# A change to a kernel

A Trainium2 kernel in raw Bass. Each change is traced through the code before it is run; then its result is given, and at the end why.

## The inputs

From the reference program:

~~~python
D_MODEL = 1024
BATCH = 1
SEQ = 256
DEPTH = 2
HEAD_DIM = 64
MIX_WIDTH = D_MODEL
DIFF_WIDTH = MIX_WIDTH // 2
MOBA_WIDTH = MIX_WIDTH - DIFF_WIDTH
DIFF_HEADS = DIFF_WIDTH // (2 * HEAD_DIM)
DIFF_V_DIM = 2 * HEAD_DIM
MOBA_HEADS = MOBA_WIDTH // HEAD_DIM
PROJ_WIDTH = 3 * DIFF_WIDTH + 3 * MOBA_WIDTH
N_BIAS_HEADS = DIFF_HEADS + MOBA_HEADS
D_FF = ((8 * D_MODEL // 3 + 127) // 128) * 128
CONV_WIDTH = 3
DIFF_Q_BLOCK = 128
MOBA_BLOCK = 256
MOBA_TOPK = 3
MOBA_Q_CHUNK = 64
REL_BUCKETS = 32
REL_MAX_EXACT = REL_BUCKETS // 2
REL_MAX_DISTANCE = 1024
NORM_EPS = 1e-6
GRID_W = 64
CTX_LEN = 256
MIX_WIDTH_2 = D_MODEL
A_HEADS = MIX_WIDTH_2 // (2 * HEAD_DIM)
A_WIDTH = A_HEADS * HEAD_DIM
DECAY_LORA = 64
ICLR_LORA = 64
GATE_LORA = 128
B_HEADS = MIX_WIDTH_2 // (2 * HEAD_DIM)
B_KV_HEADS = 2
WINDOW = 128
BLOCK = 128
C_HEADS = MIX_WIDTH_2 // (2 * HEAD_DIM)
NA_KH = 8
NA_KW = 16
NA_QC = 16
NA_KC = 32
D_HEADS = MIX_WIDTH_2 // (2 * HEAD_DIM)
D_KV_HEADS = 2
def setup_inputs(seed=0):
    out = dict(first_inputs(seed))
    for name, value in second_inputs(seed + 1).items():
        if name != "x":
            out[name + "_2"] = value
    return out
def setup_inputs(seed=0):
    import zlib
    import numpy as np
    out = dict(_drawn_inputs(seed))
    spreads = {}
    factors = {'ln_attn_g': 3.881,
     'qk_norm_g': 5.699,
     'diff_subln_g': 6.801,
     'ln_ffn_g': 4.736,
     'conv_b': 4.69,
     'g_post_mix_2': 13.652,
     'g_pre_ff_2': 11.17,
     'g_post_ff_2': 16.459,
     'a_w2_2': 22.273,
     'a_a0_2': 6.065,
     'a_gn_w_2': 24.531,
     'a_gn_b_2': 56.944,
     'b_sink_2': 45.798,
     'c_rpb_2': 10.391,
     'd_q_gain_2': 8.0,
     'd_k_gain_2': 8.0,
     'a_k_k_2': 2.757,
     'a_r_k_2': 4.145}
    for name, (base, spread) in spreads.items():
        noise = np.random.default_rng([zlib.crc32(name.encode()), seed]).standard_normal(out[name].shape)
        drawn = base * np.exp(spread * noise) if base else spread * noise
        out[name] = __import__('jax').numpy.asarray(drawn.astype(out[name].dtype))
    for name, factor in factors.items():
        out[name] = (out[name] * factor).astype(out[name].dtype)
    return out
~~~

## The kernel

This version passes the check below. Parts that the changes do not touch are left out, as marked.

~~~python
import math
from contextlib import ExitStack
import numpy as np
import concourse.bass as bass
from concourse import mybir
F32 = mybir.dt.float32
U8 = mybir.dt.uint8
R32 = mybir.dt.float32r
ALU = mybir.AluOpType
ACT = mybir.ActivationFunctionType
AX_X = mybir.AxisListType.X
P = 128
D = 1024
KT = D // P
SEQ = 256
TT = SEQ // P
# ... lines 17 to 35 left out
NCH = 2 * SEQ // CH
# ... lines 37 to 39 left out
HIGH = 3
# ... lines 41 to 47 left out
def constants():
    f = np.float32
    keep, first = {}, {}
# ... lines 51 to 79 left out
    keep["near"] = tile(in_window)
# ... lines 81 to 93 left out
FIRST, FIRST_AT = packed(constants()[1])
# ... lines 95 to 105 left out
def first_and_second_block(nc, I, consts, out):
    with ExitStack() as ctx:
# ... lines 108 to 133 left out
        half = sb("half", [P, 4 * NCH])
# ... lines 135 to 176 left out
        acc_at, tr_at, sc_at = {}, {}, {}
        fills = [0, 0, 0]
        def stage(key, acc=0, tr=0, sc=0):
            acc_at[key], tr_at[key], sc_at[key] = fills
            fills[0] += acc
            fills[1] += tr
            fills[2] += sc
        acc_full, tr_full, sc_full = sem("acc_full"), sem("tr_full"), sem("sc_full")
# ... lines 185 to 187 left out
        POOLS = {"acc": (banks, acc_full, acc_drained), "tr": (trs, tr_full, tr_drained), "sc": (scs, sc_full, sc_drained)}
        def bank(pool, f):
            return POOLS[pool][0][f % len(POOLS[pool][0])]
        def claim(pe, pool, f):
            b, _, drained = POOLS[pool]
            if f >= len(b):
                pe.wait_ge(drained[f % len(b)], f // len(b))
            return b[f % len(b)]
        def filled(eng, pool, f):
            b, full, _ = POOLS[pool]
            eng.wait_ge(full, f + 1)
            return b[f % len(b)]
        def drain(pool, f):
            _, _, drained = POOLS[pool]
            return drained[f % len(drained)]
        def wait_drained(eng, pool, f):
            _, _, drained = POOLS[pool]
            eng.wait_ge(drained[f % len(drained)], f // len(drained) + 1)
        chunks = []
        release = []
        chunk_at = {}
# ... lines 209 to 211 left out
        def r32(v):
            row = arena.shape[1]
            p0, at = v.offset // row, v.offset % row
            last = at + sum(step * (n - 1) for step, n in list(v.ap)[1:])
# ... lines 216 to 219 left out
        def plan_tok(key, w, kts, f0, blocks, pieces=None):
# ... lines 221 to 223 left out
            for c, tts in enumerate(blocks):
                f0 += len(tts)
                order = pieces or range(0, kts, 4)
# ... lines 227 to 284 left out
        def ahead_act(act, g):
            g = min(g, chunk_at["out2_0"] - 1) if held[0] else g
            while splits["high"] < len(split_chunks) and split_chunks[splits["high"]] <= g:
                n = splits["high"]
                c = split_chunks[n]
                wait_landed(act, c)
                if n >= HIGH:
                    act.wait_ge(*release[split_chunks[n - HIGH]])
                act.activation(r32(high_slot(c)[:, 0:size(c)]), raw_slot(c)[:, 0:size(c)], ACT.Copy).then_inc(high_made, 1)
                splits["high"] += 1
        def ahead_dve(dve, g):
            g = min(g, chunk_at["out2_0"] - 1) if held[1] else g
            while splits["low"] < len(split_chunks) and split_chunks[splits["low"]] <= g:
                n = splits["low"]
                c = split_chunks[n]
                dve.wait_ge(high_made, n + 1)
                w = raw_slot(c)[:, 0:size(c)]
                dve.tensor_tensor(r32(w), w, r32(high_slot(c)[:, 0:size(c)]), ALU.subtract).then_inc(split_made, 1)
                splits["low"] += 1
        def parts(pe, g):
            pe.wait_ge(split_made, split_no[g] + 1)
            return shaped(high_slot(g), g), shaped(raw_slot(g), g)
        def both(pair, cut):
            return tuple(r32(cut(x)) for x in pair)
        def mm3(pe, ps, a, b, first, last):
            (ah, al), (bh, bl) = a, b
            pe.matmul(ps, ah, bh, start=first, stop=False)
            pe.matmul(ps, ah, bl, start=False, stop=False)
            return pe.matmul(ps, al, bh, start=False, stop=last)
        LAT = [0, 1]
        ALL = [0, 1, 2, 3]
# ... lines 316 to 322 stand in the diff
        def pairs(ncols):
            return [(c, min(c + 256, ncols)) for c in range(0, ncols, 256)]
        for l in range(DEPTH):
            plan_norm(("attn", l))
# ... lines 327 to 378 left out
        plan_norm(("ff", 0, 0))
        EIGHTHS, ET = 8, FT2 // 8
        def plan_ff1(e):
            stage(("ff1", e), acc=ET)
            plan_feat(("ff1", e), I["w_ff1_2"][0][:, e * ET * P:(e + 1) * ET * P], pairs(ET * P), pair_fills(("ff1", e), ET))
# ... lines 384 to 397 stand in the diff
        plan_feat("proj1", I["w_in_odd_2"][0][:, 0:512], pairs(512), [f + 6, f + 8])
        plan_tok("proj1_d", I["w_in_odd_2"][0][:, 1536:2304], KT, f + 8, [LATS, ALL])
        plan_tok("proj1_v", I["w_in_odd_2"][0][:, 1024:1536], KT, f + 14, [ALL])
        stage("attC", acc=16, tr=16, sc=8)
# ... lines 402 to 434 left out
        first = r0.take(FIRST.shape[1])
# ... lines 436 to 460 left out
        def norm_turned(eng, key, tt):
            pool, f = norm_fill(key, tt, 1)
            eng.wait_ge(POOLS[pool][1], f + 1)
        def norm_square(act, norm, tt):
            key, src, ready, gain, shift, dst = norm
            n = norm_tile(key, tt)
            ready(act, tt)
            act.activation(dst[0][:, :, tt * P:(tt + 1) * P], src[:, tt, :].rearrange("p (a b) -> p a b", b=P), ACT.Square,
                           scale=D ** -0.5, accum_out=norm_ms[:, n:n + 1]).then_inc(norm_summed, 1)
        def norm_pool(pool, key, tts=range(TT)):
            for tt in tts:
                n = norm_tile(key, tt)
                pool.wait_ge(norm_summed, n + 1)
                pool.tensor_scalar(norm_ms[:, n:n + 1], norm_ms[:, n:n + 1], EPS, None, ALU.add).then_inc(norm_mean, 1)
                pool.wait_ge(norm_mean, n + 1)
                pool.tensor_tensor(norm_rs[:, n:n + 1], norm_ms[:, n:n + 1], half[:, 0:1], ALU.pow).then_inc(norm_rstd, 1)
        def norm_scale(dve, norm, tt):
            key, src, ready, gain, shift, dst = norm
            n = norm_tile(key, tt)
            ready(dve, tt)
            if norm_n[key]:
                before = [k for k in norm_n if norm_n[k] == norm_n[key] - 1][0]
                norm_turned(dve, before, tt)
            dve.wait_ge(norm_rstd, n + 1)
            dve.tensor_scalar(xn[:, tt, :], src[:, tt, :], norm_rs[:, n:n + 1], None, ALU.mult).then_inc(norm_xn, 1)
        def norm_turn(pe, key, tt):
            pe.wait_ge(norm_xn, norm_tile(key, tt) + 1)
            for half in range(2):
                pool, f = norm_fill(key, tt, half)
                ps = claim(pe, pool, f)
                for k in range(4):
                    kt = 4 * half + k
                    ins = pe.transpose(ps[:, k * P:(k + 1) * P], xn[:, tt, kt * P:(kt + 1) * P], ident)
                ins.then_inc(POOLS[pool][1], 1)
        def norm_quarter(norm, tt, half):
            key, src, ready, gain, shift, dst = norm
            hi, lo = (v[:, 4 * half:4 * half + 4, tt * P:(tt + 1) * P] for v in dst)
            cols = [(4 * half + k, slice(k * P, (k + 1) * P)) for k in range(4)]
            return norm_fill(key, tt, half), hi, lo, cols
        def norm_high(act, norm, tt):
            key, src, ready, gain, shift, dst = norm
            if shift:
                f, hi, lo, cols = norm_quarter(norm, tt, 1)
# ... lines 504 to 507 left out
            for half in range(2):
                f, hi, lo, cols = norm_quarter(norm, tt, half)
# ... lines 510 to 517 left out
        def norm_low(dve, norm, tt, half):
            key, src, ready, gain, shift, dst = norm
            f, hi, lo, cols = norm_quarter(norm, tt, half)
            if shift and half == 0:
                ps = filled(dve, *f)
                for k, (kt, c) in enumerate(cols):
                    ins = dve.tensor_scalar(lo[:, k, :], ps[:, c], gain(kt), shift(kt), ALU.mult, ALU.add)
                ins.then_inc(drain(*f), 1)
            dve.wait_ge(norm_high_set, 2 * norm_tile(key, tt) + half + 1)
            if shift:
                wait_drained(dve, *f)
                dve.tensor_tensor(r32(lo), lo, r32(hi), ALU.subtract).then_inc(mod_norm_done, 1)
            else:
                for k, (kt, c) in enumerate(cols):
                    ins = dve.scalar_tensor_tensor(r32(lo[:, k, :]), bank(*f)[:, c], gain(kt), r32(hi[:, k, :]), ALU.mult, ALU.subtract)
                ins.then_inc(drain(*f), 1)
        def norm_dve(dve, *norms, scaled=0):
            for n, norm in enumerate(norms):
                if n >= scaled:
                    norm_scale(dve, norm, 0)
                early = not norm[4] and norm[0] not in TWO_POOLS
                if early:
                    norm_low(dve, norm, 0, 0)
                if n >= scaled:
                    norm_scale(dve, norm, 1)
                for tt in range(TT):
                    for half in range(2):
                        if not early or tt or half:
                            norm_low(dve, norm, tt, half)
        def norm_ready(pe, key, tt, half):
            if key[0] in ("mix", "ff"):
                first_mod = min(n for k, n in norm_n.items() if k[0] in ("mix", "ff"))
                pe.wait_ge(mod_norm_done, 4 * (norm_n[key] - first_mod) + 2 * tt + half + 1)
            else:
                wait_drained(pe, *norm_fill(key, tt, half))
        def tok_gemm(pe, key, f, kts, blocks, lhsT, ready=None, before=None, pieces=None):
            g = chunk_at[key]
            order = pieces or range(0, kts, 4)
            for b, tts in enumerate(blocks):
                for k0 in order:
# ... lines 558 to 561 left out
                    for n, tt in enumerate(tts):
# ... lines 563 to 568 left out
                        if k0 == order[-1]:
                            ins.then_inc(acc_full, 1)
# ... lines 571 to 574 left out
        def tok_walk(eng, ahead, key, kts, blocks, evacuate=None, last=True):
            g = chunk_at[key]
            for b in range(blocks):
                n = -(-kts // 4)
                for i in range(n - 1):
                    ahead(eng, g + i + HIGH)
                if evacuate:
                    evacuate(b)
                if last or b + 1 < blocks:
                    ahead(eng, g + n - 1 + HIGH)
                g += n
# ... lines 586 to 593 stand in the diff
                        if i == 0 and kt % 4 == 0:
                            for tt in range(TT):
                                norm_ready(pe, norm(s), tt, kt // 4)
                        ins = mm3(pe, ps[:, cols], both(w, lambda v: v[:, kt, (i % 2) * P:(i % 2 + 1) * P]),
                                  both(uT, lambda v: v[:, kt, cols]), kt == 0, kt == KT - 1)
                    if not s:
                        ins.then_inc(acc_full, 1)
        def feat_gemm(pe, key, f, n, rhs, start=0):
            for i in range(start, n):
# ... lines 603 to 609 left out
                ins.then_inc(acc_full, 1)
# ... lines 611 to 613 left out
        class Attention:
# ... lines 615 to 647 left out
            def scores(self, pe, u):
                for m, f in enumerate(self.banks_of(u)):
                    ps = claim(pe, "acc", f)
                    pe.matmul(ps[:, 0:self.width(u)], self.q(u, m), self.k(u, m), start=True, stop=True).then_inc(acc_full, 1)
            def turn(self, pe, u):
                pe.wait_ge(att_comb, self.base + u + 1)
                b = self.blocks(u)
                for i, f in enumerate(self.tr[u]):
# ... lines 656 to 658 left out
                    ins.then_inc(tr_full, 1)
# ... lines 660 to 704 left out
            def combine(self, dve, u):
# ... lines 706 to 712 left out
                if self.diff(u):
                    link(dve, ins)
                    mix = self.mix[:, u:u + 1]
# ... lines 716 to 744 left out
            def exps(self, act, u):
                w = self.width(u)
                act.wait_ge(att_max, self.base + u + 1)
                if u >= 2:
                    act.wait_ge(tr_full, self.tr[u - 2][-1] + 1)
# ... lines 750 to 807 left out
        def setup_sync_dma(sp):
# ... lines 809 to 811 left out
            sp.dma_start(first[:, :], consts[1]).then_inc(first_landed, 16)
# ... lines 813 to 822 left out
        def setup_pool(pool):
# ... lines 824 to 826 left out
            pool.memset(half[:, :], -0.5).then_inc(half_set, 1)
            pool.wait_ge(half_set, 1)
        def setup_pe(pe):
            pe.wait_ge(ident_landed, 16)
            pe.wait_ge(params_landed, 16 * len(PARAM_GROUPS[0]))
            pe.transpose(claim(pe, "tr", tr_at["params"])[:, 0:P], prow[:, 0, :], ident).then_inc(tr_full, 1)
        LATER_FILLS = [range(1, 4), range(4, len(PARAM_GROUPS))]
        def later_params_pe(pe):
            pe.wait_ge(later_params_landed, 16 * sum(len(group) for group in PARAM_GROUPS[1:]))
            for i, groups in enumerate(LATER_FILLS):
# ... lines 837 to 839 left out
                ins.then_inc(tr_full, 1)
        def setup_bias_pe(pe):
# ... lines 842 to 844 left out
            pe.matmul(claim(pe, "sc", f)[:, 0:10], ones[0:1, :], lprod[0:1, 0:10], start=True, stop=True).then_inc(sc_full, 1)
# ... lines 846 to 849 left out
        def t5_pe(pe):
            pe.wait_ge(t5_landed, 16)
            for i in range(N_BIAS // 2):
                ps = claim(pe, "acc", acc_at["t5_rows"] + i)
                pe.matmul(ps[:, :], first_const("flip"), hankel[:, 2 * i:2 * i + 2, :], start=True, stop=True).then_inc(acc_full, 1)
# ... lines 855 to 881 left out
            dve.tensor_scalar(neg_sink[:, :], bcast[:, 2:10], -1.0, None, ALU.mult).then_inc(drain("sc", sc_at["bcast"]), 1)
            f = sc_at["t5"]
            dve.tensor_copy(t5_vec[0:N_BIAS, :], filled(dve, "sc", f)[0:N_BIAS, 0:384]).then_inc(drain("sc", f), 1)
# ... lines 885 to 919 left out
        def ada_turn(pe, att, i):
# ... lines 921 to 924 left out
            ins.then_inc(tr_full, 1)
# ... lines 926 to 931 left out
        def ada_gains(dve, att, l):
            wait_drained(dve, "tr", att.ada_tr[att.ada.index(N_ADA * (l + 1) - 1)])
# ... lines 934 to 943 left out
        def qkv_pe(pe, l):
            norm = ("attn", l)
            g = chunk_at[("qkv", l)]
            for cb in range(6):
                f = acc_at[("qkv", l)] + 2 * cb
                if cb == 0 and l:
                    order = [(k0, tt) for tt in range(TT) for k0 in (0, 4)]
                else:
                    order = [(k0, tt) for k0 in (0, 4) for tt in range(TT)]
                for n, (k0, tt) in enumerate(order):
# ... lines 954 to 960 left out
                    if k0:
                        ins.then_inc(acc_full, 1)
# ... lines 963 to 969 left out
                if cb in PREV:
                    for tt in range(TT):
# ... lines 972 to 977 left out
                        ins.then_inc(tr_full, 1)
# ... lines 979 to 1001 left out
        def qkv_pool(pool, l):
            for u in range(8 * l, 8 * l + 8):
                c = 8 * (u % 8)
                pool.wait_ge(qk_mean, u + 1)
                pool.tensor_tensor(qk_rs[:, c:c + 8], qk_ms[:, c:c + 8], half[:, 0:8], ALU.pow).then_inc(qk_rstd, 1)
        def qkv_dve(dve, l):
            g = chunk_at[("qkv", l)]
            for cb in range(6):
                ahead_dve(dve, g + 2 * cb + HIGH)
                if cb in QK:
# ... lines 1012 to 1017 left out
                    for tt in range(TT):
# ... lines 1019 to 1022 left out
                        if u >= 2:
                            dve.wait_ge(tr_full, tr_at[("qkv", l)] + u - 1)
# ... lines 1025 to 1077 left out
        def subnorm_pool(pool, l):
            pool.wait_ge(sub_mean, l + 1)
            pool.tensor_tensor(sub_rs[:, :], sub_ms[:, :], half[:, 0:8], ALU.pow).then_inc(sub_rstd, 1)
        def yT1_pe(pe, l, att):
# ... lines 1082 to 1084 left out
            for g in range(4):
# ... lines 1086 to 1091 left out
                ins.then_inc(tr_full, 1)
# ... lines 1093 to 1107 left out
                dve.scalar_tensor_tensor(r32(lo), ps[:, :], yT1_gain(l, g), r32(hi), ALU.mult, ALU.subtract).then_inc(drain("tr", f), 1)
        def out1_pe(pe, l):
            for g in (2, 3):
                wait_drained(pe, "tr", tr_at[("yT1", l)] + g)
# ... lines 1112 to 1132 stand in the diff
            for i in range(FT):
                w = parts(pe, chunk_at[("up1", l)] + i)
                f = acc_at[("up1", l)] + i
                ps = claim(pe, "acc", f)
# ... lines 1137 to 1143 left out
                ins.then_inc(acc_full, 1)
# ... lines 1145 to 1187 left out
        def down1_pe(pe, l):
# ... lines 1189 to 1191 left out
            tok_gemm(pe, ("down1", l), acc_at[("down1", l)], FT, [LAT] * 2,
                     lambda kt, tt: both(gT, lambda v: v[:, kt, tt * P:(tt + 1) * P]), lambda n: pe.wait_ge(g_done, FT * l + n),
# ... lines 1194 to 1196 left out
        uT = r2.take(KT, S2), r2.take(KT, S2)
# ... lines 1198 to 1229 left out
        squares, kk_wide = rate0, kka[1]
# ... lines 1231 to 1258 left out
        gate_ff = r4.take(2, D)
# ... lines 1260 to 1263 left out
        hid = r4.take(2, ET, S2), r4.take(2, ET, S2)
        o_ff0 = r4.take(4, D)
# ... lines 1266 to 1277 left out
            return lambda kt: mod[:, l, 3 * w * KT + kt, s:s + 1]
        def mod_mul(l, w, s):
            return lambda kt: mod_gain[:, l, w, kt, s:s + 1]
# ... lines 1281 to 1287 stand in the diff
            for i in range(AT):
                f = acc_at["projA"] + i
                act.activation(pA[:, i, :], filled(act, "acc", f)[:, :], ACT.Identity,
# ... lines 1291 to 1295 left out
            for i, func in ((12, ACT.Tanh), (14, ACT.Sigmoid)):
                wait_drained(act, "acc", acc_at["projA"] + i)
# ... lines 1298 to 1312 left out
        def projA_wait(eng):
            for i in range(AT - 4, AT):
                wait_drained(eng, "acc", acc_at["projA"] + i)
# ... lines 1316 to 1332 left out
        def projB_pe(pe):
# ... lines 1334 to 1344 left out
            def among(block, k0, n):
                if k0 == 0:
# ... lines 1347 to 1350 left out
                    for i in range(2):
                        for d in range(2):
                            s = slice(d * 64, d * 64 + 64)
                            ps = claim(pe, "tr" if i else "sc", lora_fill(i, n, d))
                            pe.matmul(ps[:, :], lora[s, i, n * P:(n + 1) * P], pA[s, 12 + i, :], start=True, stop=True)\
                              .then_inc(tr_full if i else sc_full, 1)
                else:
# ... lines 1358 to 1363 left out
                    ins.then_inc(tr_full, 1)
# ... lines 1365 to 1367 left out
            for n, tt in enumerate(QUERIES):
# ... lines 1369 to 1374 left out
                ins.then_inc(tr_full, 1)
        def dup_heads(ps, n=2):
# ... lines 1377 to 1405 left out
        def projB_dve(dve):
            tok_walk(dve, ahead_dve, "projB_kv", KT, 1)
            f = sc_at["kk_sum"]
            dve.tensor_scalar(kk_ss[:, :], filled(dve, "sc", f)[:, 0:32], 1e-24, None, ALU.max).then_inc(drain("sc", f), 1)
# ... lines 1410 to 1425 left out
            dve.wait_ge(acc_full, acc_at["projB"] + 8)
# ... lines 1427 to 1453 left out
        def yTB_turn(pe, *tiles):
            for tt in tiles:
# ... lines 1456 to 1459 left out
                ins.then_inc(tr_full, 1)
# ... lines 1461 to 1477 left out
        def kk_act(act):
            wait_drained(act, "acc", acc_at["projA"] + 7)
            for j in range(4):
                act.activation(squares[:, j, :], kf[:, j, :], ACT.Square, scale=col("a_k_k_2", j)).then_inc(kk_squared, 1)
        def kk_pool(pool):
            wait_drained(pool, "sc", sc_at["kk_sum"])
            pool.tensor_tensor(kk_rs[:, :], kk_ss[:, :], half[:, :], ALU.pow).then_inc(kk_rn, 1)
# ... lines 1485 to 1515 left out
        def under_context_pe(pe, att):
            def hook(u):
# ... lines 1518 to 1531 left out
                ins.then_inc(tr_full, 1)
# ... lines 1533 to 1640 left out
        def step_pe(pe, s):
# ... lines 1642 to 1715 left out
            for d, q in enumerate(scans):
# ... lines 1717 to 1723 left out
                ins.then_inc(acc_full, 1)
            for d, q in enumerate(scans):
# ... lines 1726 to 1731 left out
                ins.then_inc(acc_full, 1)
# ... lines 1733 to 1843 left out
        def stream_cols(x, hf, j0=0, j1=4):
# ... lines 1845 to 1851 left out
        def gn_center_dve(dve, hf):
# ... lines 1853 to 1855 left out
            y, squares = y_st[:, :, 4 * hf:4 * hf + 4, :], in_chunks(lc[0], hf)
# ... lines 1857 to 1863 left out
        def gn_pool(pool, hf):
            pool.wait_ge(gn_var_ready, hf + 1)
            pool.tensor_tensor(gn_of(gn_rs, hf), gn_of(gn_var, hf), half[:, 0:16].rearrange("p (j c) -> p j c", j=4), ALU.pow).then_inc(gn_rstd, 1)
# ... lines 1867 to 1883 left out
        def y_turned_pe(pe, hf):
            pe.wait_ge(y_normed, hf + 1)
            for jp in range(2):
# ... lines 1887 to 1892 left out
                ins.then_inc(tr_full, 1)
# ... lines 1894 to 1922 left out
            dve.tensor_tensor(x, pair(filled(dve, "sc", f)), cut(vf), ALU.mult).then_inc(drain("sc", f), 1)
# ... lines 1924 to 1926 left out
            dve.tensor_tensor(y, y, pair(filled(dve, "sc", f + 1)), ALU.mult).then_inc(drain("sc", f + 1), 1)
# ... lines 1928 to 1951 left out
        def out2_0_pe(pe):
            def among(block, k0, n):
                if (block, k0, n) == (0, 0, 0):
                    pe.wait_ge(yA_low, 2)
                    y_turned_pe(pe, 1)
                    rwkv_in_pe(pe, 1, 0)
                if (block, k0, n) == (0, 0, 1):
                    rwkv_in_pe(pe, 1, 1)
                if (block, k0, n) == (0, 0, 2):
                    pe.wait_ge(yA_low, 4)
# ... lines 1962 to 1964 left out
        gates_stored, post_squared, post_mean, post_rstd, h_updated = (
            sem("gates_stored"), sem("post_squared"), sem("post_mean"), sem("post_rstd"), sem("h_updated"))
        post_gated = sem("post_gated")
        posts = {}
        class Post:
            def __init__(self, key, l, w, streams, o, gate, squares=None, product=None, kts=None):
                self.key, self.l, self.w, self.streams, self.o, self.gate = key, l, w, streams, o, gate
                self.squares, self.product, self.kts = squares, product, kts
                self.tiles = [(s, (h_ctx if s else h_lat)[:, t, :]) for s in streams for t in range(TT)]
                n = len(self.tiles)
# ... lines 1975 to 1980 stand in the diff
            def gate_out(self, sp):
                for i, s in enumerate(self.streams):
                    at = 2 * KT * (2 * self.l + self.w)
# ... lines 1984 to 1990 left out
            def pool_rstd(self, pool, t):
                pool.wait_ge(post_mean, self.tiles_before + t + 1)
                pool.tensor_tensor(self.rs[:, t:t + 1], self.ms[:, t:t + 1], half[:, 0:1], ALU.pow).then_inc(post_rstd, 1)
            def square(self, act, hf, t, x, scratch):
                at = hf * len(self.tiles) + t
                act.activation(scratch, x, ACT.Square, scale=D ** -0.5, accum_out=self.ss[:, at:at + 1]).then_inc(post_squared, 1)
            def scalar(self, act, following):
                n = len(self.tiles)
                def squares(hf):
                    for t in range(n):
                        if following and hf and t >= 2:
                            norm_square(act, following, t - 2)
                        ps = filled(act, "acc", self.f0 + hf * n + t)
# ... lines 2004 to 2010 stand in the diff
                    self.gate_wait(dve)
                    for t in range(n):
                        f = self.f0 + hf * n + t
                        self.squared(dve, hf, t)
                        if hf:
                            self.mean(dve, t)
                        cols = slice(hf * 512, (hf + 1) * 512)
                        dve.tensor_tensor(self.o[:, t, cols], bank("acc", f)[:, :], self.gate_of(t)[:, cols], ALU.mult).then_inc(drain("acc", f), 1)
                        if hf:
                            if following and t >= 2:
                                norm_scale(dve, following, t - 2)
                            wait_drained(dve, "acc", f - n)
# ... lines 2023 to 2029 stand in the diff
                        if not hf and key in NEAR_ROUNDS:
                            near_dve(dve, NEAR_ROUNDS.index(key), t)
                        f = acc_at[key] + n * hf + t
                        ps, o = filled(dve, "acc", f), self.o[:, t, hf * 512:(hf + 1) * 512]
                        if first:
                            ins = dve.tensor_copy(o, ps[:, :])
# ... lines 2036 to 2077 stand in the diff
                   .then_inc(post_mean, 1)
            def update(self, dve, t):
                dve.wait_ge(post_rstd, self.tiles_before + t + 1)
                h = self.tiles[t][1]
                dve.scalar_tensor_tensor(h, self.o[:, t, :], self.rs[:, t:t + 1], h, ALU.mult, ALU.add).then_inc(h_updated, 1)
            def updated(self, eng, stream=0, tt=TT - 1):
                eng.wait_ge(h_updated, self.tiles_before + len(self.tiles) - (TT if stream else 0) - (TT - 1 - tt))
# ... lines 2085 to 2110 left out
        def eighth(e):
            return ("ff1", e), e * ET, ET, lambda i: tuple(v[:, e % 2, i, :] for v in hid)
        def ff0_tensor(pe, post):
            def among(key):
# ... lines 2115 to 2135 stand in the diff
                    hidden_act(act, *eighth(e))
                if 0 < e < EIGHTHS:
                    tok_walk(act, ahead_act, ("ff2", e - 1), ET, 2)
            post.round_squares(act, ("ff2", EIGHTHS - 1), following)
        def ff0_vector(dve, post, following):
            for e in range(EIGHTHS + 1):
# ... lines 2142 to 2148 stand in the diff
                norm_turn(pe, ("ff", 1, 0), tt)
            for half in range(2):
                for tt in range(TT):
                    norm_ready(pe, ("ff", 1, 0), tt, half)
# ... lines 2153 to 2162 left out
        near = [r5.take(8, SEQ)]
# ... lines 2164 to 2184 left out
        def near_dma(sp, qt, i):
            if qt == 1 and i == 0:
                sp.wait_ge(tr_full, tr_at[("norm", ("ff", 0, 0))] + 4)
# ... lines 2188 to 2199 left out
        def near_pe(pe, again, n):
            qt = 1 - again
            if n == 0:
                pe.wait_ge(near_landed[qt], 16 * 16)
            ps = claim(pe, "sc", sc_at["near"] + 4 * again + n)
            pe.matmul(ps[:, :], flip64, near_rows(hankels, 4 * qt + n), start=True, stop=True).then_inc(sc_full, 1)
        def near_used(eng):
            eng.wait_ge(sc_full, sc_at["near"] + 8)
        def near_dve(dve, again, n):
            qt, f = 1 - again, sc_at["near"] + 4 * again + n
            win = const("near")[:, qt * SEQ:(qt + 1) * SEQ].unsqueeze(1).broadcast_to([P, 2, SEQ])
            pair = lambda v: v.rearrange("p (a b) -> p a b", a=2)
            dve.tensor_tensor(pair(near_rows(near, 4 * qt + n)), pair(filled(dve, "sc", f)[:, :]), win, ALU.add).then_inc(drain("sc", f), 1)
        PK, PQ, PDQ, PDK, PV = (lambda: [acc_at["proj1"] + n for n in (0, 4, 8, 10, 14)])()
        d_mean, d_rstd, d_normed, gains_landed = sem("d_mean"), sem("d_rstd"), sem("d_normed"), sem("gains_landed")
        d_ss, d_ms, d_rs = stats(48), stats(48), stats(48)
# ... lines 2216 to 2223 stand in the diff
            tok_gemm(pe, "proj1_v", PV, KT, [ALL], token_tile)
            for n, (x, f, nh, c, lat) in enumerate(D_UNITS):
                pe.wait_ge(d_normed, n + 1)
                ps = claim(pe, "tr", tr_at["proj1"] + n)
                for j in range(nh // 2):
                    ins = pe.transpose(ps[:, j * P:(j + 1) * P], x[:, j * P:(j + 1) * P], ident)
                ins.then_inc(tr_full, 1)
        def proj1_act(act):
            for i in range(4):
                act.activation(ckT[:, i, :], filled(act, "acc", PK + i)[:, :], ACT.Copy).then_inc(drain("acc", PK + i), 1)
# ... lines 2234 to 2267 left out
        def proj1_pool(pool):
            for n, (x, f, nh, c, lat) in enumerate(D_UNITS):
                pool.wait_ge(d_mean, n + 1)
                pool.tensor_tensor(d_rs[:, c:c + nh], d_ms[:, c:c + nh], half[:, 0:nh], ALU.pow).then_inc(d_rstd, 1)
        def proj1_dve(dve):
            dve.wait_ge(gains_landed, 32)
            for key in ("proj1_k", "proj1"):
                for i in range(2):
                    wait_drained(dve, "acc", (PQ if key == "proj1" else PK) + 2 * i + 1)
# ... lines 2277 to 2308 left out
        def yT2_pe(pe, atts):
# ... lines 2310 to 2312 left out
            for g in range(4):
# ... lines 2314 to 2319 left out
                ins.then_inc(tr_full, 1)
# ... lines 2321 to 2328 left out
                ps = filled(dve, "tr", f)
                dve.wait_ge(yT2_high, g + 1)
                dve.tensor_tensor(r32(lo), ps[:, :], r32(hi), ALU.subtract).then_inc(drain("tr", f), 1)
# ... lines 2332 to 2338 stand in the diff
            eng.wait_ge(ctx_landed, 16)
        def mod_norms(l, w):
            out = []
            for s in ((1, 0) if (l, w) != (1, 1) else (0,)):
                if (l, w) == (0, 0):
                    ready = ctx_ready if s else stream_ready(DEPTH, "attn")
                else:
                    post = {(0, 1): mix0, (1, 0): ff0, (1, 1): mix1}[l, w]
                    ready = lambda eng, tt=TT - 1, post=post, s=s: post.updated(eng, s, tt)
                dst = uT1 if (l, w) == (1, 1) else tuple(v[:, :, SEQ:] if s == 0 else v[:, :, 0:SEQ] for v in uT)
                out.append((("ff" if w else "mix", l, s), h_ctx if s else h_lat, ready, mod_mul(l, w, s), mod_shift(l, w, s), dst))
            return out
# ... lines 2351 to 2359 left out
            return ready
        def mix_lhs(y):
            return lambda kt, tt: both(y, lambda v: v[:, kt, tt * P:(tt + 1) * P])
# ... lines 2363 to 2371 stand in the diff
        def norm_squares(act, *norms):
            for norm in norms:
                for tt in range(TT):
                    norm_square(act, norm, tt)
# ... lines 2376 to 2379 left out
        def norm_scalar(act, following, *norms, squared=0):
            norm_squares(act, *norms[squared:])
            norm_highs(act, *norms)
            ahead_act(act, chunk_at[following] + HIGH - 1)
# ... lines 2384 to 2387 left out
        def _(sp):
            first_sync_dma(sp)
            for g in range(len(chunks)):
# ... lines 2391 to 2405 left out
                if g == chunk_at["out2_0"] + 4:
                    ff0.gate_in(sp)
                for n, e in enumerate(range(1, 5)):
                    if g == chunk_at[("ff2", e)]:
                        near_dma(sp, 1 - n // 2, n % 2)
                if g == chunk_at["out2_1"]:
                    sp.wait_ge(tr_full, tr_at[("norm", ("mix", 1, 0))] + 4)
                    mix1.gate_in(sp)
                if g == chunk_at["ff1_1"]:
                    sp.wait_ge(tr_full, tr_at["proj1"] + 6)
                    ff1.gate_in(sp)
                if g >= RAW:
                    sp.wait_ge(*release[g - RAW])
# ... lines 2419 to 2449 left out
        def _(act):
# ... lines 2451 to 2482 left out
                step_act(act, s)
            scan_over(act)
            rwkv_out_act(act)
# ... lines 2486 to 2492 stand in the diff
            yT2_act(act)
            mix1.scalar(act, None)
            norm_scalar(act, "ff1_1", *mod_norms(1, 1))
# ... lines 2496 to 2498 left out
        def _(pe):
# ... lines 2500 to 2528 left out
            for n in (4, 5):
                wait_drained(pe, "tr", tr_at["proj1"] + n)
            for i in (6, 7):
                wait_drained(pe, "sc", sc_at["near"] + i)
# ... lines 2533 to 2540 left out
        def _(dve):
# ... lines 2542 to 2588 left out
                step_dve(dve, s)
            scan_over(dve)
            rwkv_out_dve(dve)
            mix0.vector(dve, mod_norms(0, 1)[0])
# ... lines 2593 to 2599 stand in the diff
            att_d.vector(dve)
            yT2_dve(dve)
            mix1.vector(dve, None)
            norm_dve(dve, *mod_norms(1, 1))
# ... lines 2604 to 2628 left out
~~~

## The check

Each version is built for the chip and then run in the instruction-level simulator with its race detector on. The run must end, and the outputs must be finite and agree with the reference within bounds. A version can fail by a data race, a semaphore race, a deadlock, NaN or inf, wrong values, a read of memory that it has not written, or a refusal by the build. The simulator fills memory that was never written with NaN and refuses most reads of bytes that still belong to an earlier tile. The race detector takes semaphore waits and drains, with what follows from them, as order. Queue order serves between TensorE's matmuls and transposes, except in the row-tile case below; on another engine it does not order a compute instruction's write after an earlier compute instruction's read, whatever the distance. It also counts as data races, when nothing orders them, two engines on one PSUM bank and 32-partition quadrant, reads included; two matmuls from different row tiles of one tiling mode into one bank and quadrant; and two Pool instructions in which different Q7 cores both read or both write the same 16 partitions, the cores being counted from each operand's start partition. A wait on an engine's compute instruction covers its earlier compute instructions. Most reads of SBUF or PSUM bytes last written under another tensor's name are refused, padding included.

## Change 1, to the kernel above

~~~diff
--- before.py
+++ after.py
@@ -316,7 +316,7 @@
         LATS = [2, 3]
         stage("params", tr=1)
         norm_n = {}
-        TWO_POOLS = {("attn", 1): "acc", ("ffn", 0): "acc", ("ffn", 1): "acc"}
+        TWO_POOLS = {("mix", 1, 1): "sc", ("mix", 1, 0): "sc"}
         def plan_norm(key):
             norm_n[key] = len(norm_n)
             stage(("norm", key), **({"tr": 2, TWO_POOLS[key]: 2} if key in TWO_POOLS else {"tr": 4}))
@@ -384,14 +384,17 @@
         def plan_ff2(e):
             stage(("ff2", e), acc=8)
             plan_tok(("ff2", e), I["w_ff2_2"][0][e * ET * P:(e + 1) * ET * P, :], ET, acc_at[("ff2", e)], [ALL] * 2)
+            if e == EIGHTHS - 1:
+                release[-2] = (acc_full, acc_at[("ff2", e)] + 6)
         plan_ff1(0)
         for e in range(EIGHTHS):
             if e + 1 < EIGHTHS:
                 plan_ff1(e + 1)
             plan_ff2(e)
+        CONTEXT_FIRST = [(0, 0), (0, 1), (1, 0), (1, 1), (0, 2), (0, 3), (1, 2), (1, 3)]
+        stage("near", sc=8)
         plan_norm(("mix", 1, 1))
         plan_norm(("mix", 1, 0))
-        stage("near", sc=8)
         stage("proj1", acc=4 + 4 + 4 + 2 + 4, tr=6)
         f = acc_at["proj1"]
         plan_feat("proj1_k", I["w_in_odd_2"][0][:, 512:1024], pairs(512), [f + 2, f + 4])
@@ -586,8 +589,8 @@
         def feat_gemm_by_stream(pe, key, f, n, norm, turns):
             for s, cols in ((1, slice(0, SEQ)), (0, slice(SEQ, 2 * SEQ))):
                 for i in range(n):
-                    if s and i in turns:
-                        norm_turn(pe, norm(0), turns[i])
+                    for tt in turns.get(i, ()) if s else ():
+                        norm_turn(pe, norm(0), tt)
                     w = parts(pe, chunk_at[key] + i // 2)
                     ps = claim(pe, "acc", f + i) if s else bank("acc", f + i)
                     for kt in range(KT):
@@ -1112,21 +1115,15 @@
             tok_gemm(pe, ("out1", l), acc_at[("out1", l)], KT, [LAT] * 2,
                      lambda kt, tt: both(yT1, lambda v: v[:, kt, tt * P:(tt + 1) * P]))
         def add_dve(dve, key, kts, after=None):
-            g, n = chunk_at[key], -(-kts // 4)
-            for hf in range(2):
-                for i in range(n - 1 - hf):
-                    ahead_dve(dve, g + n * hf + i + HIGH)
+            def add(hf):
                 for tt in range(TT):
                     f = acc_at[key] + 2 * hf + tt
                     ps = filled(dve, "acc", f)
                     x = h_lat[:, tt, hf * 512:(hf + 1) * 512]
                     dve.tensor_tensor(x, x, ps[:, :], ALU.add).then_inc(drain("acc", f), 1)
-                    if hf and tt == 0:
-                        ahead_dve(dve, g + 2 * n - 2 + HIGH)
                 if after:
                     after(hf)
-                if not hf:
-                    ahead_dve(dve, g + n - 1 + HIGH)
+            tok_walk(dve, ahead_dve, key, kts, 2, add, last=False)
         conv_scaled, act_done, g_full, g_high, g_done = (
             sem("conv_scaled"), sem("act_done"), sem("g_full"), sem("g_high"), sem("g_done"))
         def up1_pe(pe, l):
@@ -1281,7 +1278,7 @@
         shift_mid = stats(AT)
         shift_mid_set, shift_scaled, lora_in = sem("shift_mid_set"), sem("shift_scaled"), sem("lora_in")
         def projA_pe(pe):
-            feat_gemm_by_stream(pe, "projA", acc_at["projA"], 4, lambda s: ("mix", 0, s), {1: 0, 2: 1})
+            feat_gemm_by_stream(pe, "projA", acc_at["projA"], 4, lambda s: ("mix", 0, s), {1: [0], 2: [1]})
             feat_gemm(pe, "projA", acc_at["projA"], AT, lambda kt: both(uT, lambda v: v[:, kt, :]), 4)
         def projA_act(act):
             act.wait_ge(shift_mid_set, 1)
@@ -1975,6 +1972,7 @@
                 self.gate_landed = sem("gate_" + key)
                 self.f0 = acc_at.get("post_" + key)
                 self.ss, self.ms, self.rs = stats(2 * n), stats(n), stats(n)
+                self.order = CONTEXT_FIRST if key == "ff0" else [(hf, t) for hf in range(2) for t in range(n)]
                 self.rows_before = sum(len(p.streams) for p in posts.values())
                 self.tiles_before = sum(len(p.tiles) for p in posts.values())
                 posts[key] = self
@@ -2004,7 +2002,7 @@
                         self.square(act, hf, t, ps[:, :], self.o[:, t, hf * 512:(hf + 1) * 512])
                 tok_walk(act, ahead_act, self.product, self.kts, 2, squares, last=False)
             def squared(self, dve, hf, t):
-                dve.wait_ge(post_squared, 2 * self.tiles_before + hf * len(self.tiles) + t + 1)
+                dve.wait_ge(post_squared, 2 * self.tiles_before + self.order.index((hf, t)) + 1)
             def vector(self, dve, following):
                 n = len(self.tiles)
                 def keep_product(hf):
@@ -2023,7 +2021,7 @@
                             wait_drained(dve, "acc", f)
                             self.update(dve, t)
                 tok_walk(dve, ahead_dve, self.product, self.kts, 2, keep_product, last=False)
-            def add_round(self, dve, key, first, following=None):
+            def add_round(self, dve, key, first):
                 n = len(self.tiles)
                 def add(hf):
                     for t in range(n):
@@ -2036,42 +2034,57 @@
                         else:
                             ins = dve.tensor_tensor(o, o, ps[:, :], ALU.add)
                         ins.then_inc(drain("acc", f), 1)
-                        if following and hf:
-                            self.finish(dve, t, following)
-                    if following and not hf:
-                        self.gate_wait(dve)
-                        for t in range(n):
-                            self.squared(dve, 0, t)
-                            self.gate_half(dve, 0, t)
-                tok_walk(dve, ahead_dve, key, ET, 2, add, last=not following)
+                tok_walk(dve, ahead_dve, key, ET, 2, add)
+            def add_last(self, dve, key, following):
+                self.gate_wait(dve)
+                for n, (hf, t) in enumerate(self.order):
+                    if n < 4:
+                        near_dve(dve, 1, n)
+                    f = acc_at[key] + n
+                    o = self.o[:, t, hf * 512:(hf + 1) * 512]
+                    dve.tensor_tensor(o, o, filled(dve, "acc", f)[:, :], ALU.add).then_inc(drain("acc", f), 1)
+                    if n == 4:
+                        near_used(dve)
+                        norm_scale(dve, following, 0)
+                    if n in (1, 5):
+                        for x in (t - 1, t):
+                            self.squared(dve, 0, x)
+                            self.gate_half(dve, 0, x)
+                    if n == 5:
+                        norm_scale(dve, following, 1)
+                        for half in range(2):
+                            norm_low(dve, following, 0, half)
+                    if n == 6:
+                        for half in range(2):
+                            norm_low(dve, following, 1, half)
+                    if hf:
+                        self.finish(dve, t)
+                ahead_dve(dve, chunk_at[key] + HIGH)
             def gate_half(self, dve, hf, t):
                 cols = slice(hf * 512, (hf + 1) * 512)
                 dve.tensor_tensor(self.o[:, t, cols], self.o[:, t, cols], self.gate_of(t)[:, cols], ALU.mult).then_inc(post_gated, 1)
-            def finish(self, dve, t, following):
-                n = len(self.tiles)
+            def finish(self, dve, t):
                 self.squared(dve, 1, t)
                 self.mean(dve, t)
                 self.gate_half(dve, 1, t)
-                if t == 2:
-                    near_used(dve)
-                if t >= 2:
-                    norm_scale(dve, following, t - 2)
-                dve.wait_ge(post_gated, n + t + 1)
+                dve.wait_ge(post_gated, (3, 4, 7, 8)[t])
                 self.update(dve, t)
             def gate_of(self, t):
                 return self.gate[:, self.streams.index(self.tiles[t][0]), :]
             def gate_wait(self, eng):
                 eng.wait_ge(self.gate_landed, 16)
             def round_squares(self, act, last, following):
-                n = len(self.tiles)
-                def squares(hf):
-                    for t in range(n):
-                        if hf and t >= 2:
-                            norm_square(act, following, t - 2)
-                        wait_drained(act, "acc", acc_at[last] + hf * n + t)
-                        cols = slice(hf * 512, (hf + 1) * 512)
-                        self.square(act, hf, t, self.o[:, t, cols], self.squares[:, t, cols])
-                tok_walk(act, ahead_act, last, ET, 2, squares, last=False)
+                for n, (hf, t) in enumerate(self.order):
+                    if n in (4, 5):
+                        norm_square(act, following, n - 4)
+                    wait_drained(act, "acc", acc_at[last] + n)
+                    cols = slice(hf * 512, (hf + 1) * 512)
+                    self.square(act, hf, t, self.o[:, t, cols], self.squares[:, t, :])
+                    if n == 5:
+                        norm_high(act, following, 0)
+                    if n == 6:
+                        norm_high(act, following, 1)
+                ahead_act(act, chunk_at[last] + HIGH)
             def mean(self, dve, t):
                 n = len(self.tiles)
                 dve.scalar_tensor_tensor(self.ms[:, t:t + 1], self.ss[:, t:t + 1], EPS, self.ss[:, n + t:n + t + 1], ALU.add, ALU.add)\
@@ -2115,21 +2128,32 @@
                 def place(block, k0, n):
                     if block == 0 and key in NEAR_ROUNDS:
                         near_pe(pe, NEAR_ROUNDS.index(key), n)
-                    if block == 1 and n == 3 and key == ("ff2", EIGHTHS - 1):
-                        norm_turn(pe, ("mix", 1, 1), 0)
                 return place
+            def last_round(key, lhsT):
+                for n, (hf, t) in enumerate(CONTEXT_FIRST):
+                    if n < 4:
+                        near_pe(pe, 1, n)
+                    if n >= 6:
+                        norm_turn(pe, ("mix", 1, 1), n - 6)
+                    w = parts(pe, chunk_at[key] + hf)
+                    ps = claim(pe, "acc", acc_at[key] + n)
+                    for k in range(ET):
+                        ins = mm3(pe, ps[:, :], lhsT(k, t), both(w, lambda v: v[:, k, :]), k == 0, k == ET - 1)
+                    ins.then_inc(acc_full, 1)
             for tt in range(TT):
                 norm_turn(pe, ("ff", 0, 1), tt)
             for e in range(EIGHTHS + 1):
                 if e == 0:
-                    feat_gemm_by_stream(pe, ("ff1", 0), acc_at[("ff1", 0)], ET, lambda s: ("ff", 0, s), {2: 0, 3: 1})
+                    feat_gemm_by_stream(pe, ("ff1", 0), acc_at[("ff1", 0)], ET, lambda s: ("ff", 0, s), {2: [0], 3: [1]})
                 elif e < EIGHTHS:
                     feat_gemm(pe, ("ff1", e), acc_at[("ff1", e)], ET, lambda kt: both(uT, lambda v: v[:, kt, :]))
                 if e:
                     pe.wait_ge(hid_ready, e * ET)
-                    tok_gemm(pe, ("ff2", e - 1), acc_at[("ff2", e - 1)], ET, [ALL] * 2,
-                             lambda kt, tt: both(hid, lambda v: v[:, (e - 1) % 2, kt, tt * P:(tt + 1) * P]),
-                             before=among(("ff2", e - 1)))
+                    lhsT = lambda kt, tt: both(hid, lambda v: v[:, (e - 1) % 2, kt, tt * P:(tt + 1) * P])
+                    if e < EIGHTHS:
+                        tok_gemm(pe, ("ff2", e - 1), acc_at[("ff2", e - 1)], ET, [ALL] * 2, lhsT, before=among(("ff2", e - 1)))
+                    else:
+                        last_round(("ff2", e - 1), lhsT)
         def ff0_scalar(act, post, following):
             for e in range(EIGHTHS + 1):
                 if e < EIGHTHS:
@@ -2142,7 +2166,10 @@
                 if e < EIGHTHS:
                     hidden_dve(dve, *eighth(e))
                 if e:
-                    post.add_round(dve, ("ff2", e - 1), e == 1, following if e == EIGHTHS else None)
+                    if e < EIGHTHS:
+                        post.add_round(dve, ("ff2", e - 1), e == 1)
+                    else:
+                        post.add_last(dve, ("ff2", e - 1), following)
         ff1_tiles = ("ff1_1", FT2, FT2, lambda i: tuple(v[:, i, :] for v in hid1))
         def ff1_tensor(pe, post):
             for tt in range(TT):
@@ -2216,8 +2243,7 @@
         D_UNITS = [(dk_tok[:, tt, :], PDK + tt, 4, 16 + 4 * tt, tt - 2 if tt >= 2 else None) for tt in ALL]
         D_UNITS = [(dq_tok[:, tt, :], PDQ + tt, 8, 8 * tt, tt) for tt in range(TT)] + D_UNITS
         def proj1_pe(pe):
-            norm_turn(pe, ("mix", 1, 1), 1)
-            feat_gemm_by_stream(pe, "proj1_k", PK, 4, lambda s: ("mix", 1, s), {2: 0, 3: 1})
+            feat_gemm_by_stream(pe, "proj1_k", PK, 4, lambda s: ("mix", 1, s), {3: [0, 1]})
             feat_gemm(pe, "proj1", PQ, 4, lambda kt: both(uT, lambda v: v[:, kt, SEQ:S2]))
             token_tile = lambda kt, tt: both(uT, lambda v: v[:, kt, tt * P:(tt + 1) * P])
             tok_gemm(pe, "proj1_d", PDQ, KT, [LATS, ALL], token_tile)
@@ -2332,7 +2358,7 @@
         att = {("att1", l): att1(l) for l in range(DEPTH)}
         att_bl, att_bc, att_c, att_d = attBl(), attBc(), attC(), attD()
         mix0 = Post("mix0", 0, 0, (1, 0), o_mix0, gate_mix0, product="out2_0", kts=KT)
-        ff0 = Post("ff0", 0, 1, (1, 0), o_ff0, gate_ff, squares=uT[1].rearrange("p a b -> p (a b)").rearrange("p (t d) -> p t d", d=D))
+        ff0 = Post("ff0", 0, 1, (1, 0), o_ff0, gate_ff, squares=hid[1][:, 0])
         mix1 = Post("mix1", 1, 0, (0,), o_mix1, gate_mix1, product="out2_1", kts=KT)
         ff1 = Post("ff1", 1, 1, (0,), o_ff1, gate_ff, product="ff2_1", kts=FT2)
         def ctx_ready(eng, tt=TT - 1):
@@ -2363,9 +2389,12 @@
         block = ctx.enter_context(nc.Block())
         def post_pool(pool, post, norms):
             tiles = [(norm[0], tt) for norm in norms for tt in range(TT)]
+            context_first = post.order == CONTEXT_FIRST
             for t in range(len(post.tiles)):
-                if norms and t >= 2:
+                if norms and t >= 2 and not (context_first and t == 3):
                     norm_pool(pool, tiles[t - 2][0], [tiles[t - 2][1]])
+                if context_first and t == 2:
+                    norm_pool(pool, *[(key, [tt]) for key, tt in tiles][1])
                 post.pool_rstd(pool, t)
             for key, tt in tiles[max(len(post.tiles) - 2, 0):]:
                 norm_pool(pool, key, [tt])
@@ -2486,7 +2515,7 @@
             mix0.scalar(act, mod_norms(0, 1)[0])
             norm_scalar(act, ("ff1", 0), *mod_norms(0, 1), squared=1)
             ff0_scalar(act, ff0, mod_norms(1, 0)[0])
-            norm_scalar(act, "proj1", *mod_norms(1, 0), squared=1)
+            norm_scalar(act, "proj1", mod_norms(1, 0)[1])
             proj1_act(act)
             att_c.scalar(act)
             att_d.scalar(act)
@@ -2593,7 +2622,7 @@
             norm_dve(dve, *mod_norms(0, 1), scaled=1)
             ahead_dve(dve, chunk_at[("ff1", 0)] + HIGH - 1)
             ff0_vector(dve, ff0, mod_norms(1, 0)[0])
-            norm_dve(dve, *mod_norms(1, 0), scaled=1)
+            norm_dve(dve, mod_norms(1, 0)[1])
             ahead_dve(dve, chunk_at["proj1"] + HIGH - 1)
             proj1_dve(dve)
             att_c.vector(dve)
~~~

### Trace

1. Hunks in order.
 - `TWO_POOLS` now holds ("mix",1,1) and ("mix",1,0) with "sc". The attn 1 and ffn norms return to four `tr` fills.
 - Planning: the release of the last round's first chunk is rewritten, `CONTEXT_FIRST` is added, and `near` is staged before the norms.
 - `feat_gemm_by_stream` takes lists of turns; projA and ff1 get lists.
 - `add_dve` now goes through `tok_walk`.
 - `Post` gains `order`; `squared` uses it. `add_last`, `finish`, `round_squares` and the `post_gated` counts change.
 - The last ff2 round on PE becomes `last_round`. proj1_k turns both latent tiles at i=3.
 - The squares scratch moves from `uT[1]` to `hid[1][:,0]`.
 - `post_pool` is reordered; `norm_scalar` and `norm_dve` receive only the latent norm.

2. Chunk lifetime. `shaped` weights are indexed by k below ET, and the squares view `[:, t, :]` with t=0..3 fits ET=4, so a round has two chunks, G and G+1. `last_round` uses G at n=0,1,4,5 and G+1 at n=2,3,6,7. Could G be overwritten after fill 3? `release[-2] = (acc_full, acc_at + 6)` demands fills 0..5. G+1 keeps the count for fill 7. Covered.

3. Are both chunks split before n=2? Round 6 ends with `ahead(G6+1+HIGH)` on ACT and DVE. G=G6+2, so this reaches G+2. The final `ahead(G+HIGH)` needs only the release of G, which PE reaches after n=5 without that split. No cycle.

4. `post_gated` by hand. n=1 gates (0,0),(0,1): 1,2. n=2 `finish(0)`: 3. n=3: 4. n=5 gates (0,2),(0,3): 5,6. n=6: 7. n=7: 8. The tuple (3,4,7,8) matches. `post_squared` order is 1..8 along `CONTEXT_FIRST`. For the other posts, `order.index((hf,t))` equals hf*n+t, the old value.

5. Data in `self.o`. Round 7 fill 2 adds into cell (1,0), last written at round 6 fill 4. The rounds are adjacent in acc fills, and PE's claim needs an earlier drain of its bank. With four acc banks, fill 0 already waits for round 6 fill 4, and fill 3 for round 6 fill 7. The bank list is left out, but the old plan counts agree with four. `gate_half` follows `squared`, and ACT's square follows `wait_drained`, so the read-back and the overwrite of `o` are both ordered.

6. Scratch. Both halves now write `squares[:, t, :]`. Is the second write by ACT ordered? Square (1,0) waits for the drain of fill 2; DVE issues that add after `squared(0,0)` and `squared(0,1)` at n=1. Square (1,2) waits for fill 6, after both waits at n=5. The bytes are slot 0 of `hid`'s low part, last read by PE in round 6. Round 7 reads slot 1 ((8-1)%2), and round 7 fill 0 completes after round 6. Each tile is 512 wide, equal to S2. Ordered.

7. The interleaved norm, checked for a cycle.
 - DVE n=4 runs `near_used`, then `norm_scale(0)`, which waits for Pool. Pool does rstd 0,1, then norm tiles 0 and 1, then rstd 2. Norm tile 1 needs ACT's `norm_square(1)`, ready at h_updated 2, given by DVE n=3.
 - PE turns tile 0 at n=6, needing xn from DVE n=4, and waits for nothing from n=6 of DVE.
 - DVE n=5 waits in `norm_low(0)` for `norm_high_set`. ACT does square n=5 before `norm_high(0)`, and its drain of fill 5 was given at the start of DVE n=5. It proceeds.
 - PE fill 6 claims the bank of fill 2, drained. DVE adds fill 6, then waits for tile 1; PE's turn at n=7 needs only xn from n=5. ACT squares (1,2) before `norm_high(1)`, so `finish(2)` gets count 7.
 The chain moves forward throughout.

8. PSUM numbering. PE issues near fills 4..7 of `sc` at n=0..3 and norm fills from n=6, matching `near` staged first. Near banks are drained by DVE at n<4. `NEAR_ROUNDS` is left out; only with ff2 7 as its second entry is index 1 the same work as before. `uT` is overwritten by `norm_square` only after h_updated, hence after PE's ff1 7 reads. The turn for mix 1 0 at i=3 waits for xn from `norm_dve`, whose `norm_turned` wait covers the reuse of `xn`.

9. Waits outside the diff. SP's gate wait at "out2_1" is `tr_at[("norm", ("mix",1,0))] + 4`. That norm now has two `tr` fills, so this means two proj1 fills as well. All proj1 chunks are queued earlier, so SP waits later but is not stuck. PE's later wait on `sc` near 6,7 no longer names the last sc fills. The norm fills are covered all the same: PE passed `norm_ready`, and each `mod_norm_done` follows `wait_drained`.

10. Attn 1 and ffn norms with four `tr` fills. They become "early": DVE scales 0, finishes (0,0), scales 1, then (0,1). PE's second turn claims drains of fills 0 and 1; neither depends on it. Attn 0 has four `tr` fills too. Other PE placements of these turns are left out.

11. `add_dve`. For the second half the old code called `ahead(g+2n-2+HIGH)` after the add of tt=0; `tok_walk` calls it before. The call waits for ACT's split, which needs the release of chunk g+2n-2. PE's last chunk, g+2n-1, was split by earlier calls, and block 1 has two free banks, so PE reaches that release. A cycle would need ACT to wait for the second-half add before its own split; ACT's lines there are left out. The last call is omitted in both forms.

12. Pool list. `tiles[2:]` are the two latent tiles, handled after rstd 3; ctx 1 is handled once, at t=2, and skipped at t=3. `norm_summed` counts stay in order.

13. Weighing. No printed line gives a fault. The riskiest new access is the interleaved read of chunk G at n=4,5, closed by `release[-2]` at +6; next is the earlier `ahead` in `add_dve`, whose ACT partner is unprinted. The forecast is a pass.

Verdict before the run: it passes the check (chance of passing: 77 in 100).

### Result

The version deadlocked.

~~~text
DeadlockException: Deadlock detected!
simulate(): machine quiescent with 20 timeline(s) still parked — deadlock:
  core 0 I-1164: parked on SemWait { wait: SyncWait { sync_type: semaphore, id: 206, ant_name: Some("post_mean"), wait_mode: sem_ge_imm, wait_value: Some(9), wait_reg: None }, receive_overhead_ns: 35 }
  core 0 I-16199: parked on SemWait { wait: SyncWait { sync_type: semaphore, id: 215, ant_name: Some("d_normed"), wait_mode: sem_ge_imm, wait_value: Some(1), wait_reg: None }, receive_overhead_ns: 12 }
  core 0 I-21216: parked on SemWait { wait: SyncWait { sync_type: semaphore, id: 116, ant_name: Some("high_made"), wait_mode: sem_ge_imm, wait_value: Some(159), wait_reg: None }, receive_overhead_ns: 7 }
[cut]
~~~

## Trying a fix

The message, which is cut, shows waits for `post_mean` 9, `d_normed` 1 and `high_made` 159. By printed lines, 9 is Pool's wait for `mix1` (eight tiles precede it), `d_normed` is PE's wait in `proj1_pe`, and `high_made` is DVE's wait for an ACT split. At "out2_1" SP waits for `tr_at[("norm", ("mix", 1, 0))] + 4`. `TWO_POOLS` now gives that norm two `tr` fills, so the count includes two proj1 fills. Those need `d_normed` 1 and 2. DVE likely asks for an out2_1 chunk before that, through look-ahead `HIGH`, and SP has not queued it. Step 9 overlooked this. A repair must wait for the norm's last turn in its own pool; `norm_turned` names it. The other `+ 4`, for ("ff", 0, 0), remains right.

~~~diff
--- before.py
+++ after.py
@@ -2439,5 +2439,5 @@
                         near_dma(sp, 1 - n // 2, n % 2)
                 if g == chunk_at["out2_1"]:
-                    sp.wait_ge(tr_full, tr_at[("norm", ("mix", 1, 0))] + 4)
+                    norm_turned(sp, ("mix", 1, 0), TT - 1)
                     mix1.gate_in(sp)
                 if g == chunk_at["ff1_1"]:
~~~

`norm_turned` waits for half 1 of the last latent tile, the fourth turn and the same event that `+ 4` once named. PE issues it in proj1_k at i=3, before any wait on `d_normed`, so SP can queue out2_1 and the circle opens. All earlier turns are covered by PE order. The risk is a second fault hidden behind the deadlock, such as a race on the moved squares scratch or on the `sc` banks used by the attention. Chance of passing: 85 in 100.

The patched version passed the check.

The pass confirms that the SP wait was the fault and that no second one lay behind it in the simulator; the patched version was not run on a chip. The patch cures it: SP again waits for the norm's own last turn and no proj1 transpose, and nothing of the change is given up. That DVE looked ahead into out2_1 before giving `d_normed` rests on left-out lines of `proj1_dve`. Waiting for `+ 2` in `tr` and for the `sc` fills separately would be another form of the same mend.

## Why change 1 failed

The deciding rule comes from the code: a count that SP waits for before a load must be reachable without that load and without any load that SP issues after it. Before the change the norm staged four `tr` fills, so base plus four was its own last fill, and PE made it before any wait in `proj1_pe` on the transposed units. So the old count needed no `d_normed`. `norm_turned` keeps this whichever pool a norm uses, since it asks `norm_fill` for pool and fill. A chip would hang too; the Trainium skill's page on debugging hangs names unsatisfiable semaphore waits as a cause.

The trace in hindsight. Step 9 went wrong. It quoted the right wait and the right arithmetic, "this means two proj1 fills as well", then closed with "All proj1 chunks are queued earlier, so SP waits later but is not stuck". It assumed that nothing before those fills needs a chunk from `out2_1` on. Yet ACT and DVE split ahead of use: `tok_walk` calls `ahead(eng, g + n - 1 + HIGH)` with `HIGH = 3`, so a walk with its last call kept, over the last proj1 chunks, would reach into `out2_1`. The order inside `proj1_dve` is left out, but the lookahead and PE's wait before the transposes are printed, enough to keep the step open.

Step 13 then left this wait out of its risks. The two risks that it did name, the interleaved round with `release[-2]` and the new `add_dve`, are kept in the patched version.

To carry over. When a stage moves some of its fills to another pool, recount every wait written as that stage's base plus a constant. If one now reaches into the next stage, follow the split lookahead as well as the chunk order before calling it merely late.
